# A change to a kernel

A Trainium2 kernel in raw Bass. Each change is traced through the code before it is run; then its result is given, and at the end why.

## The inputs

From the reference program:

~~~python
D_MODEL = 2048
BATCH = 1
SEQ = 256
DEPTH = 1
S5_WIDTH = D_MODEL // 2
S5_GROUP = 16
S5_GROUPS = S5_WIDTH // S5_GROUP
S5_STATE = 64
S5_DT_MIN = 0.001
S5_DT_MAX = 0.1
DN_HEADS = 8
DN_DK = 128
DN_DV = 128
DN_QK_WIDTH = DN_HEADS * DN_DK
DN_V_WIDTH = DN_HEADS * DN_DV
DN_CONV = 4
DN_CHUNK = 64
DN_DT_MIN = 0.001
DN_DT_MAX = 0.1
FFN_DIM = 5632
FFN_CONV = 3
NORM_EPS = 1e-6
OFF_U = S5_WIDTH
OFF_QKV = OFF_U + 2 * DN_QK_WIDTH + DN_V_WIDTH
OFF_Z = OFF_QKV + DN_V_WIDTH
OFF_BETA = OFF_Z + DN_HEADS
OFF_ALPHA = OFF_BETA + DN_HEADS
OFF_GS = OFF_ALPHA + D_MODEL
N_IN = OFF_GS + D_MODEL
SPLITS = [OFF_U, OFF_QKV, OFF_Z, OFF_BETA, OFF_ALPHA, OFF_GS]
GRID_W = 64
CTX_LEN = 256
D_MIX = D_MODEL
D_ATTN = D_MIX // 2
D_RWKV = D_MIX - D_ATTN
HEAD_DIM = 64
N_HEADS_A = D_ATTN // HEAD_DIM
N_KV_HEADS = 4
GQA_GROUP = N_HEADS_A // N_KV_HEADS
WINDOW = 128
BLOCK = 128
BAND = BLOCK + 2 * WINDOW
ROPE_BASE = 10000.0
RWKV_HEAD = 64
N_HEADS_R = D_RWKV // RWKV_HEAD
def setup_inputs(seed=0):
    out = dict(first_inputs(seed))
    for name, value in second_inputs(seed + 1).items():
        if name != "x":
            out[name + "_2"] = value
    return out
def setup_inputs(seed=0):
    import zlib
    import numpy as np
    out = dict(_drawn_inputs(seed))
    spreads = {}
    factors = {'mix_norm_w': 4.271,
     's5_log_dt': 38.352,
     's5_a_re': 64.0,
     's5_a_im': 38.128,
     's5_b_re': 52.584,
     's5_b_im': 54.912,
     's5_c_re': 53.32,
     's5_c_im': 53.736,
     'dn_norm_w': 8.0,
     'ffn_norm_w': 3.855,
     'final_norm_w': 2.742,
     'ada_b_2': 2.781,
     'norm1_g_2': 5.249,
     'norm2_g_2': 26.113,
     'attn_sink_2': 8.0,
     'w_up_2': 13.557,
     'k_k_2': 200.0,
     'k_a_2': 5.173,
     'lnx_g_2': 172.43,
     'lnx_b_2': 200.0,
     'w0_2': 3.664}
    for name, (base, spread) in spreads.items():
        noise = np.random.default_rng([zlib.crc32(name.encode()), seed]).standard_normal(out[name].shape)
        drawn = base * np.exp(spread * noise) if base else spread * noise
        out[name] = jnp.asarray(drawn.astype(out[name].dtype))
    for name, factor in factors.items():
        out[name] = (out[name] * factor).astype(out[name].dtype)
    return out
~~~

## The kernel

This version passes the check below. Parts that the changes do not touch are left out, as marked.

~~~python
import concourse.bass as bass
from concourse import mybir
from contextlib import ExitStack, contextmanager
import numpy as np
F32 = mybir.dt.float32
F32R = mybir.dt.float32r
U32 = mybir.dt.uint32
ALU = mybir.AluOpType
ACT = mybir.ActivationFunctionType
AX = mybir.AxisListType
ds = bass.ds
P = 128
# ... lines 13 to 28 left out
DECAY = float(np.float32(np.exp(-0.5)))
# ... lines 30 to 33 left out
    def did(self, name):
        assert self.names[self.k % len(self.names)] == name, (self.names[self.k % len(self.names)], name)
        self.k += 1
        return self.sem
    def at(self, i, name):
        return self.sem, i * len(self.names) + (self.names.index(name) + 1)
    def before(self, i, bodies=1):
# ... lines 41 to 55 left out
PARAMS = [("mix_norm", 16), ("ffn_norm", 16), ("final_norm", 16), ("a_re", 32), ("a_im", 32),
          ("log_dt", 32), ("s5_d", 8), ("conv", 96), ("dn_norm", 1), ("a_log", 1), ("dt_bias", 1),
          ("ffn_conv", 264), ("ada_b", 96), ("norm1", 16), ("norm2", 16), ("final2", 16),
          ("sink", 16), ("ts_prev", 28), ("ts_next", 28), ("w0", 16), ("a0", 16), ("k_k", 8),
# ... lines 60 to 65 left out
def program(nc, d):
    ctx = ExitStack()
    with ctx:
# ... lines 69 to 73 left out
        def steps(name, names):
            return Steps(sem(name), names.split())
# ... lines 76 to 166 left out
        na = steps("na", "sq0 sq1 sq2 sq3 sqrt")
        nv = steps("nv", "var rec h0 h1 h2 h")
        np_ = steps("np_", "sum")
        sa = steps("split_act", "hi0 hi1 hi2 hi3")
        sv = steps("split_dve", "lo0 lo1 lo2 lo3")
# ... lines 172 to 181 left out
        def split_hi(act, rnd, k, width=PW):
# ... lines 183 to 187 left out
            act.activation(w_hi[:, k % 4, 0:width], raw[:, k // 2, (k % 2) * PW:(k % 2) * PW + width],
                           ACT.Copy).then_inc(hi_ready, 1)
# ... lines 190 to 253 left out
        def split_act(act, m, out_hi, n, shift=None):
            for q in range(4):
                act.wait_ge(*nv.at(n, ("h0", "h1", "h2", "h")[q]))
                if shift is None:
                    act.activation(out_hi[:, 4 * q:4 * q + 4, :], hf[:, 4 * q:4 * q + 4, :], ACT.Copy)\
# ... lines 259 to 283 left out
        def b4(n):
            return quarters(pa[n])
        ada_landed = [sem(f"ada_landed{n}") for n in range(4)]
        ada_used, ada_copied, ada_cols, cv_in = sem("ada_used"), sem("ada_copied"), sem("ada_cols"), sem("cv_in")
        cva = steps("cva", "silu")
        q_names = " ".join
        s5_in, s5_ct_in, io_in, mask_in = sem("s5_in"), sem("s5_ct_in"), sem("io_in"), sem("mask_in")
        s5ca = steps("s5_coef_act", "dt mag sin half")
        s5cv = steps("s5_coef_dve", "p1 p2 done")
        s5v = steps("s5_v", q_names(
# ... lines 294 to 296 left out
        s5a = steps("s5_a", q_names(["u"] + [f"sp_{q} sn_{q} hs_{q} sq_{q} cos_{q}" for q in range(4)] + ["gelu"]))
        s5p = steps("s5_p", q_names([f"bu_{q}" if q == 0 else f"bu_{q} y_{q - 1}" for q in range(4)] + ["y_3"]))
        l2a = steps("l2_a", "sq sqrt")
        l2v = steps("l2_v", "eps rec mul")
        l2p = steps("l2_p", "sum")
        rwa = steps("rows_act", "beta exp ln ea egc kdec cols")
        rwv = steps("rows_dve", "neg g gc kdec")
        rwp = steps("rows_pe", "cols")
        dna = steps("dn_a", q_names(["k v q e1 bv"] + [f"vn{c}" for c in range(NCH)] + ["sq sqrt"]))
        dnv = steps("dn_v", q_names(
            ["sel df kb el qg kg kd em at aqm aq init"] + [f"ur{c} st{c}" for c in range(NCH)]
            + ["var rec o1 o2"]))
        dnp = steps("dn_p", q_names(
            ["gc eg be kt kk kq vt"] + [f"ks{c} vn{c} o{c} st{c}" for c in range(NCH)] + ["sum"]))
# ... lines 311 to 313 left out
        glu_v = steps("glu_v", "out")
        mrg_v, mrg_a, mrg_lo = steps("mrg_v", "sum"), sem("mrg_hi"), sem("mrg_lo")
# ... lines 316 to 360 left out
        def ada_act(act, block, m):
            act.wait_ge(ada_used, block * 4 + 4)
            act.wait_ge(ada_cols, block)
            act.activation(ada_row[0:2], po[m][0:2, :], ACT.Copy).then_inc(ada_copied, 1)
# ... lines 365 to 369 left out
        def s5_coef_act(act):
            act.activation(s_w[:, 0, :], pcol("log_dt", 0, 32), ACT.Exp).then_inc(s5ca.did("dt"), 1)
            act.wait_ge(*s5cv.at(0, "p1"))
            act.activation(s_w[:, 2, :], s_w[:, 1, :], ACT.Exp).then_inc(s5ca.did("mag"), 1)
            act.wait_ge(*s5cv.at(0, "p2"))
            act.activation(s_w[:, 6, :], s_w[:, 3, :], ACT.Sin).then_inc(s5ca.did("sin"), 1)
            act.activation(s_w[:, 7, :], s_w[:, 3, :], ACT.Sin, scale=0.5).then_inc(s5ca.did("half"), 1)
# ... lines 377 to 416 left out
        def s5_act(act):
            with act.Fori(0, 8) as i:
# ... lines 419 to 421 left out
                act.activation(s_u[:], u[:, ds(i, 1), :], ACT.Copy).then_inc(s5a.did("u"), 1)
                for q in range(4):
# ... lines 424 to 426 left out
                    act.activation(s_sin[:, b, 0, :], s_fr[:, b, :], ACT.Sin, scale=2 * PI_IN)\
                       .then_inc(s5a.did(f"sp_{q}"), 1)
                    act.activation(s_sin[:, b, 1, :], s_fr[:, b, :], ACT.Sin, scale=-2 * PI_IN)\
                       .then_inc(s5a.did(f"sn_{q}"), 1)
                    act.wait_ge(*(s5a.at(i, f"cos_{q - 1}") if q else s5a.before(i)))
                    act.activation(s_hs[:], s_fr[:, b, :], ACT.Sin, scale=PI_IN).then_inc(s5a.did(f"hs_{q}"), 1)
# ... lines 433 to 435 left out
                    act.activation(s_cos[:, b, :], s_hs[:], ACT.Copy, scale=-2.0, bias=1.0)\
# ... lines 437 to 542 left out
        def unit_dve(dve, n, base_t, scale):
            with dve.Fori(0, 4) as i:
                j = i + 4 * n
                dve.wait_ge(*l2p.at(j, "sum"))
                dve.tensor_scalar(d_rn[:], pa[0][:].rearrange("p (a t) -> p a t", a=2), EPS, scale,
# ... lines 548 to 554 left out
        def rows_act(act):
            act.activation(d_rows[H8, 2, :], graw[H8, 0, :], ACT.Sigmoid).then_inc(rwa.did("beta"), 1)
            act.wait_ge(*rwv.at(0, "neg"))
            act.activation(d_g[H8, 1, :], d_g[H8, 1, :], ACT.Exp).then_inc(rwa.did("exp"), 1)
            act.wait_ge(*rwa.at(0, "exp"))
            act.activation(d_g[H8, 1, :], d_g[H8, 1, :], ACT.Ln, bias=1.0).then_inc(rwa.did("ln"), 1)
            act.activation(d_el[H8, 0, 0:1], pcol("a_log")[H8], ACT.Exp).then_inc(rwa.did("ea"), 1)
            act.wait_ge(*rwv.at(0, "gc"))
            act.activation(d_rows[H8, 1, :], d_rows[H8, 0, :], ACT.Exp).then_inc(rwa.did("egc"), 1)
            act.wait_ge(*rwv.at(0, "kdec"))
            act.activation(d_g[H8, 0, :], d_g[H8, 0, :], ACT.Exp).then_inc(rwa.did("kdec"), 1)
            act.wait_ge(*rwp.at(0, "cols"))
            act.activation(d_cols[:], pa[0][:, 0:48].rearrange("p (a b c) -> p a b c", a=2, b=3), ACT.Copy)\
               .then_inc(rwa.did("cols"), 1)
        def rows_dve(dve, link):
            g0, g1 = d_g[H8, 0, :], d_g[H8, 1, :]
            link(dve.tensor_scalar(g0, graw[H8, 1, :], pcol("dt_bias")[H8], None, ALU.add))
            link(dve.tensor_scalar(g1, g0, -1.0, None, ALU.mult))
            dve.tensor_tensor(g1, g1, g0, ALU.min).then_inc(rwv.did("neg"), 1)
            dve.wait_ge(*rwa.at(0, "ea"))
            link(dve.scalar_tensor_tensor(g1, g0, 0.0, g1, ALU.max, ALU.add))
# ... lines 576 to 583 left out
            dve.tensor_tensor(g0.rearrange("p (c t) -> p c t", t=C), gcc[:, :, C - 1:C].broadcast_to([HEADS, NCH, C]),
# ... lines 585 to 649 left out
        def dn_act(act):
            with act.Fori(0, 4) as i:
                act.wait_ge(*dnv.before(i))
                settle(act)
                act.activation(d_k[:], qkv[:, ds(i * 2 + 8, 2), :], ACT.Copy).then_inc(dna.did("k"), 1)
                act.activation(d_v[:], qkv[:, ds(i * 2 + 16, 2), :], ACT.Copy).then_inc(dna.did("v"), 1)
                act.activation(d_q[:], qkv[:, ds(i * 2, 2), :], ACT.Copy).then_inc(dna.did("q"), 1)
                act.wait_ge(*dnv.at(i, "df"))
                act.activation(d_e1[:], d_e1[:], ACT.Exp).then_inc(dna.did("e1"), 1)
                act.wait_ge(*dnp.at(i, "vt"))
                settle(act)
                for a in range(2):
                    for t in range(2):
                        m = a * 2 + t
                        last = act.activation(d_bv[:, m, :], pa[3][:, m * P:m * P + P], ACT.Copy,
                                              scale=d_cols[:, t, 1, ds(i * 2 + a, 1)])
                last.then_inc(dna.did("bv"), 1)
                for c in range(NCH):
                    _, r = tok(c)
                    act.wait_ge(*dnp.at(i, f"vn{c}"))
                    act.activation(d_vn[r], pa[1][r, 0:2 * P].rearrange("p (a n) -> p a n", a=2), ACT.Copy)\
# ... lines 671 to 677 left out
        def dn_dve(dve):
            def b2(n):
                return pa[n][:].rearrange("p (a t) -> p a t", a=2)
            with dve.Fori(0, 4) as i:
# ... lines 682 to 700 left out
                dve.wait_ge(*dnp.at(i, "kt"))
# ... lines 702 to 711 left out
                dve.tensor_tensor(i_a[:], b4(0), i_a[:], ALU.mult).then_inc(dnv.did("at"), 1)
# ... lines 713 to 715 left out
                dve.tensor_tensor(d_at[:], b4(2), d_at[:], ALU.mult).then_inc(dnv.did("aq"), 1)
# ... lines 717 to 742 left out
        def dn_pe(pe):
# ... lines 744 to 748 left out
            with pe.Fori(0, 4) as i:
# ... lines 750 to 755 left out
                each(lambda a, t, m, s: pe.transpose(pa[3][:, m], d_k[:, a, s], ident[:]), "kt")
# ... lines 757 to 761 left out
                each(lambda a, t, m, s: pe.transpose(pa[3][:, m], d_v[:, a, s], ident[:]), "vt")
# ... lines 763 to 782 left out
                    for a in range(2):
                        o = slice(a * T + c * C, a * T + c * C + C)
                        pe.matmul(pa[2][:, o], d_s[:, a, :], d_qg[:, a, cols], start=True, stop=False)
                        mm = pe.matmul(pa[2][:, o], d_vn[r, a, :], d_at[r, 2 * a + t, r], start=False, stop=True)
                    mm.then_inc(dnp.did(f"o{c}"), 1)
                    for a in range(2):
                        mm = pe.matmul(pa[3][:, a * P:a * P + P], d_kd[r, 2 * a + t, :], d_vn[r, a, :], start=True, stop=True)
                    mm.then_inc(dnp.did(f"st{c}"), 1)
                    ada_chunk_dn(pe, i, c)
                pe.wait_ge(*dna.at(i, "sq"))
                pe.matmul(pa[0][:], ones[:], d_qg[:], start=True, stop=True).then_inc(dnp.did("sum"), 1)
                ada_columns(pe, i + ADA_DN)
        xc = sb("xc", [KD, T], A0 + 32)
        hc_hi = sb("hc_hi", [KD, T], A0, F32R)
        hc_lo = sb("hc_lo", [KD, T], A0 + 16, F32R)
        T2 = 2 * T
        zkv = sb("zkv", [16, T2], A0 + 32)
        zk, zv = zkv[:, 0:8, :], zkv[:, 8:16, :]
        zl = sb("zl", [2, T2], A0 + 64)
        kv = sb("kv", [4, T2], A0 + 68)
        zg = sb("zg", [2, T], A0 + 76)
        zr = sb("zr", [8, T], A0)
        q = sb("q", [8, T], A0 + 8)
        ts0 = sb("ts0", [28], A0 + 78)
        t_cos = sb("t_cos", [T], H0)
        t_sin = sb("t_sin", [T], H0 + 1)
        t_perm = sb("t_perm", [P], H0 + 2)
        t_rot = sb("t_rot", [T], H0 + 2.5)
        t_q = sb("t_q", [T], H0 + 3.5)
        t_s = sb("t_s", [4, T2], H0 + 4.5)
        t_v = sb("t_v", [4, T], H0 + 12.5)
        t_band = sb("t_band", [2, T2], H0 + 16.5)
        t_pt = sb("t_pt", [4, 4, P], H0 + 20.5)
        t_dg = sb("t_dg", [4, P], H0 + 28.5)
        t_st = sb("t_st", [4, 4], H0 + 30.5)
        def pair(name, shape, offset, size):
            return [sb(f"{name}{e}", shape, offset + e * size) for e in range(2)]
        k_s, k_a = pair("k_s", [T2], H0, 2), pair("k_a", [T2], H0 + 4, 2)
        k_kd = sb("k_kd", [T2], H0 + 8)
        k_cs = sb("k_cs", [T2], H0 + 10)
        k_gi = sb("k_gi", [T2], H0 + 12)
        k_gp = sb("k_gp", [T2], H0 + 14)
        j_a, j_t = pair("j_a", [4, P], H0, 2), pair("j_t", [4, P], H0 + 4, 2)
        j_tt, j_p = pair("j_tt", [4, P], H0 + 8, 2), pair("j_p", [4, P], H0 + 12, 2)
        k_kk = sb("k_kk", [T2], H0 + 16)
        k_vt = sb("k_vt", [4, P], H0 + 18)
        k_g, k_bh, k_kh = (pair(n, [T2], H0 + o, 2) for n, o in (("k_g", 20), ("k_bh", 24), ("k_kh", 28)))
        R2, R3, R4, RAW = A0 + 16, A0 + 68, A0 + 78.25, 32
        k_ah = pair("k_ah", [T2], R2, 2)
        k_rh = pair("k_rh", [T], R2 + 4, 1)
        k_nv = pair("k_nv", [2, P], R2 + 6, 1)
        k_ur, k_u, k_S, k_st = (pair(n, [P], R2 + o, 0.5)
                                for n, o in (("k_ur", 8), ("k_u", 9), ("k_S", 10), ("k_st", 11)))
        k_y = sb("k_y", [T], R2 + 12)
        k_x = sb("k_x", [T], R2 + 13)
        k_bo = sb("k_bo", [T], R2 + 14)
        k_ln = sb("k_ln", [T], R2 + 15)
        k_masks = sb("k_masks", [10, P], R3)
        k_bd = sb("k_bd", [P], R3 + 5)
        k_w = sb("k_w", [4, P], R3 + 5.5)
        k_rst = sb("k_rst", [T2], R4)
        k_nt = pair("k_nt", [4, P], R4 + 2.75, 2)
        k_nrm = sb("k_nrm", [T2], R4 + 6.75)
        k_bt, k_kt, k_ab, k_ak = (pair(n, [4, P], RAW + o, 2)
                                  for n, o in (("k_bt", 0), ("k_kt", 4), ("k_ab", 8), ("k_ak", 12)))
        o_hi = sb("o_hi", [KD, T], H0, F32R)
        o_lo = sb("o_lo", [KD, T], H0 + 16, F32R)
        def order(e):
            return range(NCH) if e == 0 else range(NCH - 1, -1, -1)
        xc_in = sem("xc_in")
        mix_set = sem("mix_set")
        att_in, rwk_in = sem("att_in"), sem("rwk_in")
        k_up_in, k_gate_in = sem("k_up_in"), sem("k_gate_in")
        rop = steps("rope_pe", "rot")
        rov = steps("rope_dve", "sin cos add")
        vtp, vta = sem("att_v_pe"), sem("att_v_act")
        ata = steps("att_act", "q p0 p1 p2 p3 e t0 t1 t2 t3 o")
        atv = steps("att_dve", "s0 s1 s2 s3 m0 m1 m2 m3 c n d den r g0 g1 g2 g3")
        atp = steps("att_pe", "s0 s1 s2 s3 t0 t1 t2 t3 o")
        low_a = sem("low_act")
# ... lines 863 to 870 stand in the diff
                    + " ".join(f"cs{e} sm{e} t{e} kd{e} b0{e} b1{e} kh{e} ah{e} bo{e}" for e in range(2))
                    + " bo2 kq sq "
                    + " ".join((" ".join(f"im{e}{x} nt{e}{x}" + (f" ab{e}{x} ak{e}{x}" if x == "l" else "")
                                         for e in range(2))) + (" init eps " if x == "c" else " ")
                               + turns_of(x, [["ur{e}{x}{c}"], ["sa{e}{x}{c}", "sb{e}{x}{c}"]], "part{s}" if x == "c" else "")
                               + (" kk rh0 rh1" if x == "c" else "") for x in "cl")
                    + " y1 yc eps2 rec2 n1 n2 bv add out")
        rkp = steps("rk_p", "s0 a0 s1 a1 vt bt0 kt0 bt1 kt1 "
                    + " ".join(f"head0{x} head1{x} "
                               + " ".join(f"im{e}{x} nt{e}{x}" + (f" ab{e}{x} ak{e}{x}" if x == "l" else "")
                                          for e in range(2)) + f" nv0{x} nv1{x} " + ("sum " if x == "c" else "")
                               + turns_of(x, [["ks{e}{x}{c}"], ["u{e}{x}{c}"],
                                              (["y{e}{x}{c}"] if x == "l" else []) + ["st{e}{x}{c}"]])
                               for x in "cl")
                    + " mean gate bonus var")
        k0a, k0v, k0p = steps("k0_act", "sqrt"), steps("k0_dve", "kq sq eps rec kk"), steps("k0_pe", "sum")
        bank = (pa, po)
        jinv = [(sem(f"jinv_pe{e}"), sem(f"jinv_dve{e}"), (j_a[e][:], j_t[e][:], j_tt[e][:], j_p[e][:]), bank[e],
                 "tt" if e == 0 else "t") for e in range(2)]
        def mix_scales(dve, link, row, scale, g):
            link(dve.scalar_tensor_tensor(nscale[:, row, :], scale, 1.0, pcol(g, 0, KD), ALU.add, ALU.mult))
        def project2(pe):
            def piece(rnd, k, o, half, wide, turn):
                tiles = [(s, half * 8 + s) for s in range(8)]
                if not wide:
                    return products(pe, rnd, k, tiles, o % 4, h_hi, h_lo, half == 0, half == 1, turn)
                if turn is not None:
                    pe.wait_ge(free[o % 4], turn)
                pe.wait_ge(lo_ready, rnd * 8 + k + 1)
                for n, (s, t) in enumerate(tiles):
                    hi, lo = (w[:, k % 4, s * P:s * P + P] for w in (w_hi, w_lo))
                    for w, ctx_in, lat_in, last in ((lo, hc_hi, h_hi, False), (hi, hc_lo, h_lo, False),
                                                    (hi, hc_hi, h_hi, True)):
                        first = half == 0 and n == 0 and w is lo
                        end = half == 1 and n == 7 and last
                        pe.matmul(po[o % 4][:, 0:T], w, ctx_in[:, t, :], start=first, stop=False,
                                  skip_group_check=True)
                        mm = pe.matmul(po[o % 4][:, T:T2], w, lat_in[:, t, :], start=False, stop=end,
                                       skip_group_check=True)
                return mm
            def part(rounds, r_off, wide):
                with pe.Fori(0, rounds) as i:
                    for k in range(8):
                        turn = i + (TURN0["w_in2"] + r_off) if k % 2 == 0 else None
                        piece(i + (ROUND0["w_in2"] + r_off), k, k // 2, k % 2, wide(k // 2), turn).then_inc(used, 1)
            part(5, 0, lambda o: True)
            part(1, 5, lambda o: o < 2)
            part(4, 6, lambda o: False)
        def shifted(dve, out, src, n, wide, at, inc):
            if wide:
                out, src = (v.rearrange("p (s t) -> p s t", s=2) for v in (out, src))
                a, b = (slice(None), slice(1, T)), (slice(None), slice(0, T - 1))
            else:
                a, b = (slice(1, T),), (slice(0, T - 1),)
            P0 = (slice(None),)
            dve.tensor_scalar(out, src, ts0[:, n], None, ALU.mult).then_inc(shift_sum, 1)
            dve.wait_ge(shift_sum, at + 1)
            dve.scalar_tensor_tensor(out[P0 + a], src[P0 + b], par[:, ds_of(COL["ts_prev"], n)], out[P0 + a],
                                     ALU.mult, ALU.add).then_inc(shift_sum, 1)
            dve.wait_ge(shift_sum, at + 2)
            dve.scalar_tensor_tensor(out[P0 + b], src[P0 + a], par[:, ds_of(COL["ts_next"], n)], out[P0 + b],
                                     ALU.mult, ALU.add).then_inc(inc, 1)
        shift_sum = sem("shift_sum")
        def ds_of(col, n):
            return ds(n.start + col, 1) if not isinstance(n, slice) else slice(col + n.start, col + n.start + 1)
        def rope_pe(pe, n0, tile, count):
            for j in range(count):
                pe.wait_ge(*rov.before(n0 + j))
                pe.matmul(pa[0][:, 0:T], t_perm[:], tile(j), start=True, stop=True).then_inc(rop.did("rot"), 1)
        def rope_dve(dve, n0, tile, count):
            for j in range(count):
                n = n0 + j
                dve.wait_ge(*rop.at(n, "rot"))
                dve.tensor_tensor(t_rot[:], pa[0][:, 0:T], t_sin[:], ALU.mult).then_inc(rov.did("sin"), 1)
                dve.tensor_tensor(tile(j), tile(j), t_cos[:], ALU.mult).then_inc(rov.did("cos"), 1)
                dve.wait_ge(*rov.at(n, "cos"))
                dve.tensor_tensor(tile(j), tile(j), t_rot[:], ALU.add).then_inc(rov.did("add"), 1)
                dve.wait_ge(*rov.at(n, "add"))
        def att_v_pe(pe):
            for j in range(2):
# ... lines 951 to 955 left out
        def att_v_act(act):
            for j in range(2):
                act.wait_ge(vtp, j + 1)
                act.activation(t_v[:, :, j * P:j * P + P], pa[1][:].rearrange("p (n c) -> p n c", n=4), ACT.Copy)\
# ... lines 960 to 984 left out
        def att_act(act, g):
            with act.Fori(0, 4) as i:
# ... lines 987 to 989 left out
                act.activation(t_q[:], q[:, ds(b, 1), :], ACT.Copy).then_inc(ata.did("q"), 1)
                act.wait_ge(*atv.at(b, "n"))
                for n in range(4):
                    act.activation(t_s[:, n, :], t_s[:, n, :], ACT.Exp, bias=t_st[:, 1, n:n + 1], scale=0.125,
                                   accum_out=t_st[:, 2, n:n + 1]).then_inc(ata.did(f"p{n}"), 1)
                act.wait_ge(*atv.at(b, "d"))
                act.activation(t_st[:, 3, :], t_st[:, 3, :], ACT.Exp).then_inc(ata.did("e"), 1)
                for n in range(4):
                    act.wait_ge(*atp.at(b, f"t{n}"))
                    act.activation(t_pt[:, n], quarters(po[n]), ACT.Copy).then_inc(ata.did(f"t{n}"), 1)
                act.wait_ge(*atp.at(b, "o"))
                settle(act)
                act.activation(q[:, ds(b, 1), :], po[0][:, 0:T], ACT.Copy).then_inc(ata.did("o"), 1)
# ... lines 1003 to 1027 left out
        def ffn_up_act(act, phase, f, round_act):
            def body(i, rnd, k):
# ... lines 1030 to 1037 left out
                if k % 4 == 3:
                    act.wait_ge(ff_prod, j + (KF * f + 1))
                    settle(act)
                    act.activation(f_hi[:, ds(j, 1), :], conv_v[:], ACT.Copy).then_inc(ff_hi, 1)
            round_act(act, phase, 22, body)
        def ffn_up_dve(dve, phase, f, round_dve, conv):
            def body(i, rnd, k):
                o, j = k // 2, i * 2 + k // 4
                w = lambda n: par[:, ds(i * 4 + (COL["ffn_conv"] + 88 * n + o), 1)]
                at = i * 8 + (CONV0 + 2 * o)
                if k % 4 == 1 and f == 0:
                    dve.wait_ge(used, rnd * 8 + k + 1)
                    conv(dve, conv_a[:], o, w, 3, at).then_inc(free[o], 1)
                if k % 4 == 3:
                    dve.wait_ge(used, rnd * 8 + k + 1)
                    if f == 0:
                        conv(dve, conv_v[:], o, w, 3, at).then_inc(free[o], 1)
                        dve.wait_ge(*freed(phase, i, 4, o))
                        dve.wait_ge(ff_silu, j + 1)
                        dve.tensor_tensor(conv_v[:], conv_v[:], conv_a[:], ALU.mult).then_inc(ff_prod, 1)
                        dve.wait_ge(ff_prod, j + 1)
                    else:
                        dve.wait_ge(*freed(phase, i, 4, o - 1))
                        dve.tensor_tensor(conv_v[:], po[o][:, 0:T], conv_a[:], ALU.mult).then_inc(free[o], 1)
                        dve.wait_ge(*freed(phase, i, 4, o))
                        dve.sem_inc(ff_prod, 1)
                    dve.wait_ge(ff_hi, j + (KF * f + 1))
                    dve.tensor_tensor(f_lo[:, ds(j, 1), :], conv_v[:], f_hi[:, ds(j, 1), :].bitcast(F32),
                                      ALU.subtract).then_inc(ff_lo, 1)
            round_dve(dve, phase, 22, body)
        def ffn_down_act(act, phase, final=False):
            def body(i, final):
                for q in range(24):
                    if not final or q + LOOK < 24:
                        split_hi(act, i * 3 + (ROUND0[phase] + q // 8), q % 8 + LOOK, down_width(q + LOOK))
            with act.Fori(0, 3 if final else 4) as i:
                body(i, False)
            if final:
                body(3, True)
        def ffn_down_dve(dve, phase, f, final=False):
            def body(i, final):
                for q in range(24):
                    rnd = i * 3 + (ROUND0[phase] + q // 8)
                    if q % 6 == 5:
                        o = q // 6
                        xt = x[:, ds(i * 4 + o, 1), :]
                        dve.wait_ge(used, rnd * 8 + q % 8 + 1)
                        if f:
                            dve.scalar_tensor_tensor(xt, po[o][:, 0:T], mod[:, ds(i * 4 + (80 + o), 1)], xt,
                                                     ALU.mult, ALU.add).then_inc(free[o], 1)
                        else:
                            dve.tensor_tensor(xt, po[o][:, 0:T], xt, ALU.add).then_inc(free[o], 1)
                    if not final or q + LOOK < 24:
                        split_lo(dve, rnd, q % 8 + LOOK, down_width(q + LOOK))
            with dve.Fori(0, 3 if final else 4) as i:
                body(i, False)
            if final:
                body(3, True)
        def half(a):
            return slice(64 * a, 64 * a + 64)
        def off(x):
            return 0 if x == "c" else T
        def rk_pool(pool):
            def load(j, n, landed):
                pool.dma_start(k_w[:, n:n + 2], d["rk_w"][ds(j, 1), :, n:n + 2, :].rearrange("a p n c -> p (a n) c"))\
                    .then_inc(landed, 16)
            load(0, 0, k_up_in)
            load(0, 2, k_gate_in)
            with pool.Fori(1, 8) as j:
                pool.wait_ge(*rkp.at(j - 1, "a1"))
                settle(pool)
                load(j, 0, k_up_in)
                pool.wait_ge(*rkp.before(j))
                settle(pool)
                load(j, 2, k_gate_in)
        def rk_act(act):
            with act.Fori(0, 8) as j:
                def then(ins, name):
                    ins.then_inc(rka.did(name), 1)
                    act.wait_ge(*rka.at(j, name))
                for e in range(2):
                    act.wait_ge(*rkp.at(j, f"s{e}"))
                    settle(act)
                    then(act.activation(k_s[e][:], bank[e][0][:], ACT.Sigmoid, bias=par[:, ds(j + (COL["w0"] + 8 * e), 1)]),
                         f"s{e}")
                    act.wait_ge(*rkp.at(j, f"a{e}"))
# ... lines 1124 to 1136 stand in the diff
                    then(act.activation(k_kt[e][:], quarters(bank[e][3]), ACT.Copy), f"kt{e}")
                for x in "cl":
                    for e in range(2):
                        act.wait_ge(*rkp.at(j, f"nv{e}{x}"))
                        act.activation(k_nv[e][:], bank[e][1][:, 0:T].rearrange("p (n c) -> p n c", n=2), ACT.Copy)\
                           .then_inc(rka.did(f"nv{e}{x}"), 1)
                    if x == "c":
                        act.wait_ge(*rkv.at(j, "eps"))
                        act.activation(k_nrm[:], k_nrm[:], ACT.Sqrt).then_inc(rka.did("sqrt"), 1)
                    for s in range(NCH):
                        for e in range(2):
                            c = order(e)[s]
                            r = half(c % 2)
                            act.wait_ge(*rkp.at(j, f"u{e}{x}{c}"))
                            act.activation(k_u[e][r], bank[e][1][r, 0:P], ACT.Copy).then_inc(rka.did(f"u{e}{x}{c}"), 1)
                act.wait_ge(*rkp.at(j, f"y0l{NCH - 1}"))
                then(act.activation(k_y[:], pa[2][:, 0:T], ACT.Copy), "y0")
                act.wait_ge(*rkv.at(j, "yc"))
                then(act.activation(k_ln[:], k_y[:], ACT.Square), "sq2")
                act.wait_ge(*rkv.at(j, "eps2"))
                then(act.activation(k_ln[:], k_ln[:], ACT.Sqrt), "sqrt2")
        def first_keys_dve(dve):
            dve.tensor_scalar(k_kk[:], zk[:, 0, :], pcol("k_k"), None, ALU.mult).then_inc(k0v.did("kq"), 1)
            dve.wait_ge(*k0v.at(0, "kq"))
            dve.tensor_tensor(k_nrm[:], k_kk[:], k_kk[:], ALU.mult).then_inc(k0v.did("sq"), 1)
            dve.wait_ge(*k0p.at(0, "sum"))
            dve.tensor_scalar(k_nrm[:], pa[2][:], 1e-12, None, ALU.max).then_inc(k0v.did("eps"), 1)
            dve.wait_ge(*k0a.at(0, "sqrt"))
            dve.reciprocal(k_nrm[:], k_nrm[:]).then_inc(k0v.did("rec"), 1)
            dve.wait_ge(*k0v.at(0, "rec"))
            dve.tensor_tensor(k_kk[:], k_kk[:], k_nrm[:], ALU.mult).then_inc(k0v.did("kk"), 1)
            dve.wait_ge(*k0v.at(0, "kk"))
        def rk_dve(dve):
            with dve.Fori(0, 8) as j:
                def then(ins, name):
                    ins.then_inc(rkv.did(name), 1)
                    dve.wait_ge(*rkv.at(j, name))
                def signal(ins, name):
                    ins.then_inc(rkv.did(name), 1)
                def scale(name, e=0):
                    return par[:, ds(j + (COL[name] + 8 * e), 1)]
                def tile(v, lat=False):
                    w = v[:, ds(j, 1), T:T2] if lat else v[:, ds(j, 1), :]
                    return w.rearrange("p a t -> p (a t)")
                dve.wait_ge(*rkp.before(j))
                signal(dve.tensor_copy(k_bh[1][:], tile(zv)), "vs")
# ... lines 1183 to 1189 stand in the diff
                    dve.wait_ge(*rka.at(j, f"a{e}"))
# ... lines 1191 to 1199 stand in the diff
                then(dve.tensor_tensor(k_bo[:], k_bo[:], k_x[:], ALU.add), "bo2")
                then(dve.tensor_scalar(k_kk[:], zkv[:, ds(j + 1, 1), :].rearrange("p a t -> p (a t)"),
                                       par[:, ds(j + (COL["k_k"] + 1), 1)], None, ALU.mult), "kq")
                signal(dve.tensor_tensor(k_nrm[:], k_kk[:], k_kk[:], ALU.mult), "sq")
                for x in "cl":
                    for e in range(2):
                        m = 6 + 2 * e
                        dve.wait_ge(*rkp.at(j, f"im{e}{x}"))
                        signal(dve.tensor_tensor(j_a[e][:], quarters(bank[e][0]), bc4(k_masks[:, 6:7, :]), ALU.mult),
                               f"im{e}{x}")
                        dve.wait_ge(*rkp.at(j, f"nt{e}{x}"))
                        signal(dve.tensor_tensor(k_nt[e][:], quarters(bank[e][1]), bc4(k_masks[:, m:m + 1, :]), ALU.mult),
                               f"nt{e}{x}")
                        if x == "l":
                            m = bc4(k_masks[:, m + 1:m + 2, :])
                            dve.wait_ge(*rkp.at(j, f"ab{e}{x}"))
                            signal(dve.tensor_tensor(k_ab[e][:], quarters(bank[e][2]), m, ALU.mult), f"ab{e}{x}")
                            dve.wait_ge(*rkp.at(j, f"ak{e}{x}"))
                            signal(dve.tensor_tensor(k_ak[e][:], quarters(bank[e][3]), m, ALU.mult), f"ak{e}{x}")
                    if x == "c":
                        dve.memset(k_S[0][:], 0.0)
                        dve.memset(k_S[1][:], 0.0).then_inc(rkv.did("init"), 1)
                        dve.wait_ge(*rkp.at(j, "sum"))
                        dve.tensor_scalar(k_nrm[:], pa[2][:], 1e-12, None, ALU.max).then_inc(rkv.did("eps"), 1)
                        dve.wait_ge(*rkv.at(j, "eps"))
                        settle(dve)
                    invert_dve(dve, j * 2 + (x == "l"), jinv, k_masks)
                    for s in range(NCH):
                        for e in range(2):
                            c = order(e)[s]
                            r, n = half(c % 2), c // 2
                            dve.wait_ge(*rkp.at(j, f"ks{e}{x}{c}"))
                            dve.wait_ge(*rka.at(j, f"nv{e}{x}"))
                            signal(dve.tensor_tensor(k_ur[e][r], k_nv[e][r, n, :], bank[e][0][r, 0:P], ALU.subtract),
                                   f"ur{e}{x}{c}")
                        for e in range(2):
                            c = order(e)[s]
                            end = off(x) + c * C + (C - 1 if e == 0 else 0)
                            g = k_g[e][:, end:end + 1]
                            dve.wait_ge(*rkp.at(j, f"st{e}{x}{c}"))
                            then(dve.scalar_tensor_tensor(k_st[e][:], bank[e][3][:, 0:P], g, k_bd[:], ALU.mult, ALU.mult),
                                 f"sa{e}{x}{c}")
                            signal(dve.scalar_tensor_tensor(k_S[e][:], k_S[e][:], g, k_st[e][:], ALU.mult, ALU.add),
                                   f"sb{e}{x}{c}")
                        if x == "c":
                            part = k_nrm[:, s * P:s * P + P]
                            dve.wait_ge(*rka.at(j, "sqrt"))
                            signal(dve.reciprocal(part, part), f"part{s}")
                    if x == "c":
                        dve.wait_ge(*rkv.at(j, f"part{NCH - 1}"))
                        signal(dve.tensor_tensor(k_kk[:], k_kk[:], k_nrm[:], ALU.mult), "kk")
                        for e in range(2):
                            signal(dve.tensor_tensor(k_rh[e][:], tile(zr), k_g[e][:, T:T2], ALU.mult), f"rh{e}")
                dve.wait_ge(*rka.at(j, "y0"))
                then(dve.tensor_tensor(k_y[:], po[2][:, 0:T], k_y[:], ALU.add), "y1")
                dve.wait_ge(*rkp.at(j, "mean"))
                then(dve.scalar_tensor_tensor(k_y[:], pa[0][:, 0:T], -1.0 / 64, k_y[:], ALU.mult, ALU.add), "yc")
                dve.wait_ge(*rkp.at(j, "var"))
                then(dve.tensor_scalar(k_ln[:], pa[0][:, 0:T], 1.0 / 64, 64e-5, ALU.mult, ALU.add), "eps2")
                dve.wait_ge(*rka.at(j, "sqrt2"))
                then(dve.reciprocal(k_ln[:], k_ln[:]), "rec2")
                then(dve.tensor_tensor(k_y[:], k_y[:], k_ln[:], ALU.mult), "n1")
                then(dve.tensor_scalar(k_y[:], k_y[:], scale("lnx_g"), scale("lnx_b"), ALU.mult, ALU.add), "n2")
                dve.wait_ge(*rkp.at(j, "bonus"))
                then(dve.tensor_tensor(k_x[:], pa[2][:, 0:T], tile(zv, True), ALU.mult), "bv")
                then(dve.tensor_tensor(k_y[:], k_y[:], k_x[:], ALU.add), "add")
                then(dve.tensor_tensor(tile(zr), pa[1][:, 0:T], k_y[:], ALU.mult), "out")
        def rk_pe(pe):
            with pe.Fori(0, 8) as j:
                pe.wait_ge(k_up_in, j * 16 + 16)
                pe.wait_ge(*rkv.before(j))
                settle(pe)
                for e in range(2):
                    for n in range(2):
                        pe.matmul(bank[e][n][:], k_w[half(e), n, :], zl[half(e), n, :], start=True, stop=True)\
                          .then_inc(rkp.did("sa"[n] + str(e)), 1)
                pe.wait_ge(*rkv.at(j, "vs"))
                for n in range(4):
                    mm = pe.transpose(pa[3][:, n * P:n * P + P], k_bh[1][:, n * P:n * P + P], ident[:])
                mm.then_inc(rkp.did("vt"), 1)
                for e in range(2):
# ... lines 1281 to 1283 left out
                    mm.then_inc(rkp.did(f"bt{e}"), 1)
                    pe.wait_ge(*rkv.at(j, f"kh{e}"))
                    if e == 0:
                        pe.wait_ge(*rka.at(j, "vt"))
                    for n in range(4):
                        mm = pe.transpose(bank[e][3][:, n * P:n * P + P], k_kh[e][:, n * P:n * P + P], ident[:])
                    mm.then_inc(rkp.did(f"kt{e}"), 1)
                pe.wait_ge(*rkv.at(j, "bo1"))
                pe.wait_ge(*rka.at(j, "kt1"))
                for x in "cl":
                    if x == "l":
                        pe.wait_ge(*rkv.at(j, "rh1"))
                    for a in range(2):
                        for e in range(2):
# ... lines 1298 to 1301 left out
                            if a:
                                pe.wait_ge(*rkp.at(j, f"head{e}{x}"))
                            for out, (name, w, m) in zip(bank[e], products_of):
# ... lines 1305 to 1310 left out
                                if a:
                                    mm.then_inc(rkp.did(f"{name}{e}{x}"), 1)
                            if a == 0:
                                mm.then_inc(rkp.did(f"head{e}{x}"), 1)
                    for e in range(2):
                        pe.wait_ge(*rkv.at(j, f"nt{e}{x}"))
                        for a in range(2):
                            for n in range(2):
                                o = n * P + 64 * a
                                mm = pe.matmul(bank[e][1][:, o:o + 64], k_nt[e][:, 2 * a + n, :],
                                               k_vt[:, n + (2 if x == "l" else 0), half(a)], start=True, stop=True)
                        mm.then_inc(rkp.did(f"nv{e}{x}"), 1)
                    if x == "c":
                        pe.wait_ge(*rkv.at(j, "sq"))
                        pe.matmul(pa[2][:], k_bd[:], k_nrm[:], start=True, stop=True).then_inc(rkp.did("sum"), 1)
# ... lines 1326 to 1329 left out
                    pe.wait_ge(*rka.at(j, f"nv1{x}"))
# ... lines 1331 to 1333 left out
                    for s in range(NCH):
                        for e in range(2):
# ... lines 1336 to 1341 left out
                            pe.matmul(bank[e][0][r, 0:P], k_ah[e][:, off(x) + c * C:off(x) + c * C + C], k_S[e][:],
                                      start=True, stop=True).then_inc(rkp.did(f"ks{e}{x}{c}"), 1)
                        for e in range(2):
# ... lines 1345 to 1352 left out
                            mm.then_inc(rkp.did(f"u{e}{x}{c}"), 1)
                        for e in range(2):
# ... lines 1355 to 1357 left out
                            pe.wait_ge(*rka.at(j, f"u{e}{x}{c}"))
                            if x == "l":
# ... lines 1360 to 1362 left out
                                for a in range(2):
                                    pe.matmul(y[half(a), o], k_u[e][r, half(a)], k_ab[e][r, 2 * a + n, r],
                                              start=False, stop=False)
                                    mm = pe.matmul(y[half(a), o], k_vt[r, blk, half(a)], k_ak[e][r, 2 * a + n, r],
                                                   start=False, stop=True)
                                mm.then_inc(rkp.did(f"y{e}{x}{c}"), 1)
                            pe.matmul(bank[e][3][:, 0:P], k_bt[e][r, blk, :], k_u[e][r], start=True, stop=False)
                            pe.matmul(bank[e][3][:, 0:P], k_kt[e][r, blk, :], k_vt[r, blk, :], start=False, stop=True)\
                              .then_inc(rkp.did(f"st{e}{x}{c}"), 1)
                pe.wait_ge(*rkv.at(j, "y1"))
                pe.matmul(pa[0][:, 0:T], k_bd[:], k_y[:], start=True, stop=True).then_inc(rkp.did("mean"), 1)
                pe.wait_ge(k_gate_in, j * 16 + 16)
                pe.matmul(pa[1][:, 0:T], k_w[:, 2, :], zg[:, 0, :], start=True, stop=False)
                pe.matmul(pa[1][:, 0:T], k_w[0:32, 3, :], zg[0:32, 1, :], start=False, stop=True)\
                  .then_inc(rkp.did("gate"), 1)
                pe.matmul(pa[2][:, 0:T], k_bd[:], k_bo[:], start=True, stop=True).then_inc(rkp.did("bonus"), 1)
                pe.wait_ge(*rka.at(j, "sq2"))
                pe.matmul(pa[0][:, 0:T], k_bd[:], k_ln[:], start=True, stop=True).then_inc(rkp.did("var"), 1)
        def after_rwkv(sp):
            sp.wait_ge(*rkp.before(8))
            sp.wait_ge(*rka.before(8))
# ... lines 1384 to 1403 left out
        def block2_act(act, round_act):
# ... lines 1405 to 1411 left out
            def on_kv(i, rnd, k):
                if k % 2:
                    act.wait_ge(used, rnd * 8 + k + 1)
                    settle(act)
                    act.activation(kv[:, ds(k // 2, 1), :], po[k // 2][:], ACT.Copy).then_inc(free[k // 2], 1)
            def on_q(i, rnd, k):
                if k % 2:
                    act.wait_ge(used, rnd * 8 + k + 1)
                    settle(act)
                    act.activation(q[:, ds(i * 4 + k // 2, 1), :], po[k // 2][:, 0:T], ACT.Copy)\
# ... lines 1422 to 1438 left out
            for n, src in enumerate((q, zr)):
                for m in range(2):
                    s = slice(8 * n + 4 * m, 8 * n + 4 * m + 4)
                    act.activation(o_hi[:, s, :], src[:, 4 * m:4 * m + 4, :], ACT.Copy).then_inc(sa.did(f"hi{2 * n + m}"), 1)
# ... lines 1443 to 1592 left out
        def _(act):
# ... lines 1594 to 1603 left out
            for k in range(LOOK):
                act.wait_ge(landed[k // 2], 16)
                act.activation(w_hi[:, k, :], raw[:, k // 2, (k % 2) * PW:(k % 2) * PW + PW], ACT.Copy)\
# ... lines 1607 to 1611 left out
            act.activation(graw[0:HEADS], pa[1][0:HEADS, :].rearrange("p (a t) -> p a t", a=2), ACT.Copy)\
               .then_inc(ab_read, 1)
            def on_u(i, rnd, k):
                if k % 2:
                    act.wait_ge(used, rnd * 8 + k + 1)
                    settle(act)
                    act.activation(u[:, ds(i * 4 + k // 2, 1), :], evacuate(k // 2), ACT.Copy)\
# ... lines 1619 to 1655 left out
            act.activation(ys_hi[:], u[:], ACT.Copy).then_inc(branch_done, 1)
            act.activation(yd_hi[:], z[:], ACT.Copy).then_inc(branch_done, 1)
# ... lines 1658 to 1663 left out
            def on_merge(i, rnd, k):
# ... lines 1665 to 1667 left out
                act.activation(m_hi[:, o, :], gates[:, o, :], ACT.Copy).then_inc(mrg_a, 1)
# ... lines 1669 to 1679 left out
        def _(dve):
# ... lines 1681 to 1698 left out
            def conv(dve, out, bank, w, taps, at):
                src = po[bank]
                ins = dve.tensor_scalar(out, src[:, 0:T], w(taps - 1), None, ALU.mult)
                for n, j in enumerate(range(taps - 2, -1, -1)):
# ... lines 1703 to 1705 left out
                    ins = dve.scalar_tensor_tensor(out[:, s:T], src[:, 0:T - s], w(j), out[:, s:T],
# ... lines 1707 to 1821 left out
    before = same & (t[:, None] < t[None, :])
# ... lines 1823 to 1827 left out
def layout(i):
# ... lines 1829 to 1847 left out
    bt = np.zeros((8, P, 2, P), f32)
    ct = np.zeros((8, P, 4, 2, 32), f32)
    for g in range(64):
        j, e = g // 2, g % 2
        t, q = j // 4, j % 4
        for r in range(2):
            bt[t, 32 * q + 16 * e:32 * q + 16 * e + 16, r, 64 * e:64 * e + 64] = b[r, g].T
            ct[t, 64 * e:64 * e + 64, q, r, 16 * e:16 * e + 16] = c[r, g].T
    out["s5_b"], out["s5_c"] = bt, ct
# ... lines 1857 to 1886 left out
def block2_layout(a, out, parts):
# ... lines 1888 to 1915 left out
    parts.update({
# ... lines 1917 to 1920 left out
        "a0": np.concatenate([cols(g["a0"][0, e]) for e in range(2)], 1),
# ... lines 1922 to 1950 left out
~~~

## The check

Each version is built for the chip and then run in the instruction-level simulator with its race detector on. The run must end, and the outputs must be finite and agree with the reference within bounds. A version can fail by a data race, a semaphore race, a deadlock, NaN or inf, wrong values, a read of memory that it has not written, or a refusal by the build. The simulator fills memory that was never written with NaN and refuses most reads of bytes that still belong to an earlier tile.

## Change 1, to the kernel above

~~~diff
--- before.py
+++ after.py
@@ -863,8 +863,8 @@
         def turns_of(x, names, after=""):
             return " ".join(" ".join(n.format(e=e, x=x, c=order(e)[s]) for group in names for e in range(2) for n in group)
                             + " " + after.format(s=s) for s in range(NCH))
-        rka = steps("rk_a", "s0 a0 s1 a1 vt "
-                    + " ".join(f"g{e} gi{e} gp{e} bt{e} kt{e}" for e in range(2)) + " "
+        rka = steps("rk_a", "s0 a0 s1 a1 "
+                    + " ".join(f"gi{e} gp{e} g{e} " + ("vt " if e == 0 else "") + f"bt{e} kt{e}" for e in range(2)) + " "
                     + " ".join(f"nv0{x} nv1{x} " + ("sqrt " if x == "c" else "") + turns_of(x, [["u{e}{x}{c}"]]) for x in "cl")
                     + " y0 sq2 sqrt2")
         rkv = steps("rk_v", "vs "
@@ -1124,13 +1124,14 @@
                     settle(act)
                     then(act.activation(k_a[e][:], bank[e][1][:], ACT.Sigmoid, bias=par[:, ds(j + (COL["a0"] + 8 * e), 1)]),
                          f"a{e}")
-                act.wait_ge(*rkp.at(j, "vt"))
-                then(act.activation(k_vt[:], b4(3), ACT.Copy), "vt")
                 for e in range(2):
                     act.wait_ge(*rkv.at(j, f"sm{e}"))
-                    then(act.activation(k_g[e][:], k_cs[:], ACT.Exp, scale=-DECAY), f"g{e}")
-                    then(act.activation(k_gi[:], k_cs[:], ACT.Exp, scale=DECAY), f"gi{e}")
-                    then(act.activation(k_gp[:], k_gp[:], ACT.Exp, scale=-DECAY), f"gp{e}")
+                    act.activation(k_gi[:], k_cs[:], ACT.Exp, scale=DECAY).then_inc(rka.did(f"gi{e}"), 1)
+                    act.activation(k_gp[:], k_gp[:], ACT.Exp, scale=-DECAY).then_inc(rka.did(f"gp{e}"), 1)
+                    act.activation(k_g[e][:], k_cs[:], ACT.Exp, scale=-DECAY).then_inc(rka.did(f"g{e}"), 1)
+                    if e == 0:
+                        act.wait_ge(*rkp.at(j, "vt"))
+                        act.activation(k_vt[:], b4(3), ACT.Copy).then_inc(rka.did("vt"), 1)
                     act.wait_ge(*rkp.at(j, f"bt{e}"))
                     then(act.activation(k_bt[e][:], quarters(bank[e][2]), ACT.Copy), f"bt{e}")
                     act.wait_ge(*rkp.at(j, f"kt{e}"))
@@ -1183,7 +1184,8 @@
                 for e in range(2):
                     dve.wait_ge(*rka.at(j, f"s{e}"))
                     if e:
-                        dve.wait_ge(*rka.at(j, "gi0"))
+                        dve.wait_ge(*rka.at(j, "g0"))
+                        dve.wait_ge(*rkp.at(j, "vt"))
                     s, b = (k_s[e][:], k_cs[:]) if e == 0 else (k_s[e][:, ::-1], k_cs[:, ::-1])
                     then(dve.tensor_tensor_scan(b, k_rst[:], s, 0.0, ALU.mult, ALU.add), f"cs{e}")
                     signal(dve.tensor_tensor(k_gp[:], k_cs[:], k_s[e][:], ALU.subtract), f"sm{e}")
@@ -1191,9 +1193,10 @@
                     then(dve.tensor_scalar(k_kd[:], k_a[e][:], 1.0, scale("k_a"), ALU.subtract, ALU.mult), f"t{e}")
                     then(dve.scalar_tensor_tensor(k_kd[:], k_kd[:], 1.0, tile(zk), ALU.add, ALU.mult), f"kd{e}")
                     then(dve.tensor_tensor(k_bh[e][:], k_kk[:], k_a[e][:], ALU.mult), f"b0{e}")
-                    dve.wait_ge(*rka.at(j, f"gp{e}"))
+                    dve.wait_ge(*rka.at(j, f"gi{e}"))
                     signal(dve.tensor_tensor(k_bh[e][:], k_bh[e][:], k_gi[:], ALU.mult), f"b1{e}")
                     signal(dve.tensor_tensor(k_kh[e][:], k_kd[:], k_gi[:], ALU.mult), f"kh{e}")
+                    dve.wait_ge(*rka.at(j, f"gp{e}"))
                     signal(dve.tensor_tensor(k_ah[e][:], k_kk[:], k_gp[:], ALU.mult), f"ah{e}")
                     bo = k_bo if e == 0 else k_x
                     then(dve.scalar_tensor_tensor(bo[:], k_kd[:, T:T2], scale("r_k"), tile(zr), ALU.mult, ALU.mult), f"bo{e}")
~~~

### Trace

1. Hunks in order.
 - `rka` names: old order `s0 a0 s1 a1 vt g0 gi0 gp0 bt0 kt0 g1 gi1 gp1 bt1 kt1`; new order `s0 a0 s1 a1 gi0 gp0 g0 vt bt0 kt0 gi1 gp1 g1 bt1 kt1`. Semaphore `rk_a`.
 - `rk_act`: the `vt` copy (pa[3] to `k_vt`) moves behind g0. The three Exp activations go in the order gi, gp, g and lose their self-waits (`then` becomes a bare `then_inc`). Buffers `k_cs`, `k_gi`, `k_gp`, `k_g[e]`.
 - `rk_dve`, e=1 entry: the wait on `gi0` becomes waits on `g0` and on `rkp` `vt`.
 - `rk_dve`, product part: `b1`/`kh` now wait for `gi{e}`; the wait for `gp{e}` moves in front of `ah`.

2. Does the emission order match the names? `did` asserts it. Per trip ACT emits s0, a0, s1, a1 from the untouched loop. At e=0 it emits gi0, gp0, g0, vt, bt0, kt0; at e=1 gi1, gp1, g1, bt1, kt1. These are positions 5 to 10 and 11 to 15, equal to the list. The number of names is unchanged, so the offsets from `nv0c` on, and the per-trip stride, stay as they were. Waits call `at` by name and so follow the new positions: gi0=5, gp0=6, g0=7, vt=8, kt0=10, gi1=11, gp1=12, g1=13, kt1=15, plus j strides.

3. Can a bare run of increments on `rk_a` be met by the wrong instruction? All come from ACT, and the Trainium skill's PSUM page states that the ScalarE queue is strict FIFO, with engine-attached updates firing on completion. A wait for 7 is met only by the third Exp, with gi0 and gp0 finished before it. No other engine increments `rka` in the printed lines. The count stands.

4. ACT neighbours without self-waits at e=0. gi0 reads `k_cs` and writes `k_gi`; gp0 reads and writes `k_gp`; g0 reads `k_cs` and writes `k_g[0]`; vt reads pa[3] and writes `k_vt`. No one of these reads what a neighbour writes: `k_cs` is only read twice. H0+10, +12, +14, +18 and +20 are disjoint ranges of size 2. bt0 then reads pa[2] and writes `k_bt[0]`, again separate. The removed self-waits guarded nothing between these instructions.

5. `k_cs` on trip j. cs0 uses `then`, sm0 follows, and ACT waits for sm0 before gi0. At e=1, cs1 rewrites `k_cs` while gi0 and g0 may be reading it. Since g is now last, a wait for gi0 would leave g0 open; the new wait `rka.at(j, "g0")` covers count 7, so both readers are done. On the next trip cs0 rewrites `k_cs` against g1 (13): DVE waits for `s0` of trip j+1, which lies past every count of trip j. On j=0 no earlier trip precedes.

6. `k_gp`. sm1 writes it after gp0 on ACT (6, covered by the wait for 7) and after ah0 on DVE itself, with `then` steps and waits in between. gp0 and gp1 wait for sm0 and sm1. `ah{e}` reads the in-place result, and the moved wait `rka.at(j, f"gp{e}")` stands directly before it. Closed.

7. `k_gi`. b10 and kh0 read it after gi0 (5). Is gi1 able to overwrite it under those reads? gi1 follows ACT's wait for sm1, and DVE's signals b10, kh0 and ah0 come earlier in `rkv` than sm1, from the same engine, so that count includes them. On the next trip gi0 waits for sm0, later than all of trip j. The lighter wait for b1/kh names precisely the Exp that writes `k_gi`.

8. `k_bh[1]` is the less visible link. `vs` fills it, PE transposes it into pa[3] with count `vt`, and b01 overwrites it at e=1. Formerly gi0 came after the ACT copy, which itself waited for `rkp` `vt`, so the old wait carried that order. With vt behind g0 on ACT, count 7 no longer implies it. The added `dve.wait_ge(*rkp.at(j, "vt"))` restores the order directly: the four transposes are done before cs1, hence before b01. MATMULs complete in program order, so the increment on the last transpose covers the first three.

9. `k_vt` and pa[3]. kt0's transposes write pa[3] after `pe.wait_ge(*rka.at(j, "vt"))`, now 8, so ACT's read is finished and no bank conflict arises. Readers of `k_vt` on PE come after `rka.at(j, "kt1")` (15). The old contents, read by PE on trip j-1, precede `s0` on PE's queue, whose count ACT awaited on trip j. A bt0 write goes to pa[2], a different bank from the one the vt copy reads.

10. `k_g[e]`. Its readers in the printed lines are rh0/rh1 and `g` in the sa/sb steps on DVE, all behind waits on `nv{e}c`, `sqrt` or later, above g1=13. Old readers from trip j-1 precede sm0 of trip j on DVE. PE operand lines 1298 to 1310 are left out, but that section starts behind kt1.

11. Aliases: `j_tt` lies over `k_kd`/`k_cs` and `j_p` over `k_gi`/`k_gp`. The inversion writes them after im0c, which PE issues behind kt1, so gi1, gp1 and g1 are done. Their trip j-1 readers are behind `rkp.before(j)`, which DVE awaits before sm0.

12. Is there a cycle? PE vt needs `vs`, which DVE signals first. ACT gi0 needs sm0, from s0 alone. DVE b10 needs gi0 and ah0 needs gp0, both without PE. ACT vt needs PE vt. PE kt0 needs kh0 and ACT vt. DVE e=1 needs g0 and PE vt. ACT kt0 needs PE kt0, then sm1 from DVE, which does not wait for kt0. PE bt's own waits (lines 1281 to 1283) are left out; any wait by name on b1 is met. No cycle in the printed lines.

13. Values: scales, operands and shapes are the same; only order changes. The riskiest new access is b01's write of `k_bh[1]` against PE's vt transposes, closed by the new `rkp` `vt` wait; next is cs1 against g0, closed by the `g0` wait. The forecast is a pass, with the residue in the left-out waits.

Verdict before the run: it passes the check (chance of passing: 93 in 100).

### Result

The version passed the check.

## Why change 1 passed

A near version failed with a data race:

~~~text
RaceCondition: Single-core race (core 0)
WRITE(k_bh1_170) without proper synchronization with prior op READ(k_bh1_170) which is PE instruction #16242, but this WRITE is only synchronized with PE instructions through #16241.
Prior Instruction I-11395 :  PE Matmult wait:S[rk_v]>=R[PE_tmp_11392] out=[dt.float32@pa3_set:[[512, 128], [1, 128]]] in=[dt.float32@ident_54_set:[[128, 128], [1, 128]], dt.float32@k_bh1_170_set:[[512, 128], [1, 128]]] start_tensor_calc=True stop_tensor_calc=True is_transpose=True tile_size=(128, 128) tile_position=(0, 0) 
[cut]
~~~

From that version to this one:

~~~diff
--- before.py
+++ after.py
@@ -1186,4 +1186,5 @@
                     if e:
                         dve.wait_ge(*rka.at(j, "g0"))
+                        dve.wait_ge(*rkp.at(j, "vt"))
                     s, b = (k_s[e][:], k_cs[:]) if e == 0 else (k_s[e][:, ::-1], k_cs[:, ::-1])
                     then(dve.tensor_tensor_scan(b, k_rst[:], s, 0.0, ALU.mult, ALU.add), f"cs{e}")
~~~

The weak place is `k_bh[1]`. Each trip `vs` fills it, PE transposes it into pa[3] for `vt`, and the `b01` step overwrites it. Before the change, DVE's wait on `gi0` also covered PE: ACT reached `gi0` only after `act.wait_ge(*rkp.at(j, "vt"))`. With `k_vt`'s copy moved behind `g0`, a wait on `g0` no longer says that the transposes have read the buffer.

The added `dve.wait_ge(*rkp.at(j, "vt"))` says so directly. It stands before `cs1`, hence before `b01`. Its increment sits on the last transpose, and the Trainium skill's TensorE page states that MATMULs complete in program order.

The near version lacks only this line. Its message names a write of `k_bh1_170` unordered with a PE transpose that reads it and writes pa3, with PE synchronized only through #16241. The pa3 output and the `rk_v` wait fit the `vt` transposes. The writer's instruction is cut: `b01` is likely, since the next trip's `vs` copy waits for `rkp.before(j)`. #16241 is likely the `a1` matmul, which ACT's `a1` covers.

The Exp moves hold because DVE awaits `g0`, the last reader of `k_cs`, before `cs1`, and awaits `gi{e}` and `gp{e}` before the products that read them.

On a chip. No chip run of this version is shown, and a pass in the simulator leaves that open.

The trace in hindsight. The forecast was right. Step 8 decided it: it found the order that the moved `vt` copy used to carry and the line that replaces it, and the near run confirms that line's role.

Step 12 has a false reason: "both without PE". ACT reaches gi0 and gp0 only behind its waits for `rkp` s0, a0, s1 and a1, counts 1 to 4 of the trip. Those PE matmuls stand before `vt` and wait only for `k_up_in` and `rkv.before(j)`, so the absence of a cycle still follows.

Step 11 rested on the left-out inversion, step 10 on left-out operand lines, and step 12 on left-out waits before bt. The pass settles these for the simulator.

To carry over. When a copy that waits for another engine is moved behind the instruction a third engine waits on, check which buffers that third engine overwrites on the strength of the old chain, here `k_bh[1]`, and look for a direct wait that replaces it.
